# A change to a kernel

A Trainium2 kernel in raw Bass. Each change is traced through the code before it is run; then its result is given, and at the end why.

## The inputs

From the reference program:

~~~python
D_MODEL = 1024
BATCH = 1
SEQ = 256
DEPTH = 1
GLA_HEADS = 4
GLA_DK = D_MODEL // 16
GLA_DV = D_MODEL // 8
GLA_LOWRANK = 16
GLA_TAU = 16.0
GLA_CHUNK = 64
MOBA_HEADS = 4
MOBA_DH = 128
MOBA_BLOCK = 256
MOBA_TOPK = 3
MOBA_QCHUNK = 32
NUM_BUCKETS = 32
MAX_DISTANCE = 128
MAX_EXACT = NUM_BUCKETS // 2
D_FF = 2816
FFN_RES = 0.5
EPS = 1e-6
N_MOD = 9
GLA_QK_W = GLA_HEADS * GLA_DK
GLA_V_W = GLA_HEADS * GLA_DV
MOBA_W = MOBA_HEADS * MOBA_DH
IN_SIZES = (GLA_QK_W, GLA_QK_W, GLA_V_W, GLA_LOWRANK, GLA_V_W, MOBA_W, MOBA_W, MOBA_W, D_MODEL, D_MODEL)
IN_WIDTH = sum(IN_SIZES)
DEPTH_2 = 2
HEAD_DIM = 64
CONV_CH = 256
CONV_WIDTH = 3
HGRN_HEADS = 4
HGRN_DK = 64
HGRN_DV = 64
HGRN_QK = HGRN_HEADS * HGRN_DK
HGRN_WIDTH = HGRN_HEADS * HGRN_DV
CHUNK = 64
FOX_HEADS = 8
FOX_WIDTH = FOX_HEADS * HEAD_DIM
Q_BLOCK = 128
MIX_WIDTH = CONV_CH + HGRN_WIDTH + FOX_WIDTH
MIX_IN = sum(MIX_IN_SIZES)
MASK_VALUE = -1e30
_drawn_inputs = setup_inputs
def setup_inputs(seed=0):
    out = dict(first_inputs(seed))
    for name, value in second_inputs(seed + 1).items():
        if name != "x":
            out[name + "_2"] = value
    return out
def setup_inputs(seed=0):
    import zlib
    import numpy as np
    out = dict(_drawn_inputs(seed))
    spreads = {}
    factors = {'b_ada': 4.005,
     'norm_ff1': 4.383,
     'norm_mix': 2.799,
     'b_gla_lr': 5.848,
     'gla_norm': 6.442,
     'norm_ff2': 4.536,
     'ffn1_norm_2': 3.597,
     'hgrn_out_gain_2': 8.0,
     'fox_q_gain_2': 8.0,
     'fox_k_gain_2': 8.0,
     'ffn2_norm_2': 5.39}
    for name, (base, spread) in spreads.items():
        noise = np.random.default_rng([zlib.crc32(name.encode()), seed]).standard_normal(out[name].shape)
        drawn = base * np.exp(spread * noise) if base else spread * noise
        out[name] = __import__('jax').numpy.asarray(drawn.astype(out[name].dtype))
    for name, factor in factors.items():
        out[name] = (out[name] * factor).astype(out[name].dtype)
    return out
~~~

## The kernel

This version passes the check below. Parts that the changes do not touch are left out, as marked.

~~~python
from contextlib import ExitStack
import concourse.bass as bass
from concourse import mybir
import numpy as np
F32 = mybir.dt.float32
F32R = mybir.dt.float32r
U8 = mybir.dt.uint8
ALU = mybir.AluOpType
ACT = mybir.ActivationFunctionType
AX_X = mybir.AxisListType.X
P = 128
T = 256
TT = T // P
D = 1024
KD = D // P
F = 2816
KF = F // P
RING = 4
# ... lines 19 to 48 left out
def chunk_columns():
    cols, first = [], {}
    def add(name, counts):
        first[name] = len(cols)
        cols.extend(counts)
    def ffn(i):
        add(f"up{i}", [SLOT] * KF)
        add(f"down{i}", [KF // 2 * P] * (2 * KD))
    ffn(0)
    add("in0", [SLOT] * len(GLA_CHUNKS))
    add("branch", [KD * P] * KD)
    add("out0", [SLOT] * 4)
    ffn(1)
    for layer in (1, 2):
        ffn(2 * layer)
        add(f"in{layer}", [SLOT] * len(MIX_CHUNKS))
        add(f"out{layer}", [SLOT] * 4)
# ... lines 66 to 92 left out
C_IDENT, C_ANTI, C_HEAD, C_CAUSAL = 0, 128, 256, 384
# ... lines 94 to 118 left out
def build(nc, a, out):
    with ExitStack() as ctx:
        ctx.enter_context(nc.allow_non_contiguous_dma(reason="two vectors of a few elements"))
        def sb(name, shape, dt=F32):
            return ctx.enter_context(nc.sbuf_tensor(name, shape, dt))
        def sem(name):
            return ctx.enter_context(nc.semaphore(name))
# ... lines 126 to 142 left out
        sums, sq_pair = work[:, 0:2], work[:, 2:4]
# ... lines 144 to 151 left out
        ones = sb("ones", [P, P])
# ... lines 153 to 162 left out
        place_of_sq = ExitStack()
        negc_parts = place_of_sq.enter_context(nc.sbuf_tensor("negc_parts", [P, T], F32R))
        place_of_sq.close()
        sq = sb("sq", [P, T])
        stage = sq[:].rearrange("p (a c) -> p a c", a=2)
        rstd = sb("rstd", [P, T + TT])
        gain_f = sb("gain_f", [P, KD])
        wlr = sb("wlr", [P, KD, GLR_N])
        wlr_gain = sb("wlr_gain", [P, KD, GLR_N])
        ws = sb("ws", [P, 2, 2])
        wff = sb("wff", [P, 2, KD, FF_N])
        wgl = sb("wgl", [GLR_N, 256])
        rel = sb("rel", [NUM_BUCKETS, 4])
        fbias = sb("fbias", [8, 2])
        pick_parts = sb("pick_parts", [P, 8], F32R)
        ident_r = sb("ident_r", [P, P], F32R)
        causal_r = sb("causal_r", [P, P], F32R)
        lb = sb("lb", [P, 8])
        lbt = sb("lbt", [P, 12])
        st_max = sb("st_max", [P, 2, 8])
        scratch = nc.dram_tensor("bias_by_distance", [4, 384], F32)
        intra = sb("intra", [P, 8, P])
        level_mask = sb("level_mask", [P, len(LEVELS) - 1, P], U8)
        toe = sb("toe", [P, 4, T])
        toe_row = toe[0:4, 0:2].rearrange("p a t -> p (a t)")[:, 0:384]
        sumsq_f, sq_f = toe[:, 0:2], toe[:, 2:4]
        rstd_f = toe[:, 1]
        qk_sq = toe
        second = ExitStack()
        ada_second = second.enter_context(nc.sbuf_tensor("ada_second", [P, KD, 2, D // 2], F32))
        second.close()
        def ada_half(half_, k):
            if half_:
                return ada_second[:, k]
            at = (2, 3, RING + 2, RING + 3)[k // 2]
            return ada_first[:, at, k % 2 * D:(k % 2 + 1) * D].rearrange("p (a c) -> p a c", a=2)
        hidden = ExitStack()
        hhi = hidden.enter_context(nc.sbuf_tensor("hhi", [P, KF, T], F32R))
        hlo = hidden.enter_context(nc.sbuf_tensor("hlo", [P, KF, T], F32R))
        hidden.close()
        lv = sb("lv", [P, TT, 512])
        place_of_aq_ak = ExitStack()
        mix_hi = place_of_aq_ak.enter_context(nc.sbuf_tensor("mix_hi", [P, KD, T], F32R))
        place_of_aq_ak.close()
        aq = sb("aq", [P, 4, T])
        ak = sb("ak", [P, 4, T])
        av = sb("av", [P, TT, 512])
        gat = sb("gat", [P, 20, T])
# ... lines 211 to 219 stand in the diff
        prob_t = sb("prob_t", [P, 384])
        f_gate, f_log1p = [cross[0:8, 2 * i:2 * i + 2].rearrange("p a c -> p (a c)") for i in range(2)]
        negc = prob_t[0:8, 0:T]
        accs = ctx.enter_context(nc.psum_tensor("accs", [P, 1024], F32))
        psum = [ctx.enter_context(nc.psum_tensor(f"bank{i}", [P, 512], F32)) for i in range(2)]
        wide = ctx.enter_context(nc.psum_tensor("wide", [P, 1024], F32))
        ps_score = ctx.enter_context(nc.psum_tensor("ps_score", [P, 512], F32))
        ps_turn = ctx.enter_context(nc.psum_tensor("ps_turn", [P, 512], F32))
        acc = [accs[:, 0:512], accs[:, 512:1024]]
        ps_stat, ps_mod = psum
        def bank_pair(t):
            return (accs, wide)[t % 2][:].rearrange("p (a c) -> p a c", a=2)
        merged_hi = [hhi[:, (0, 2, 12, 14)[kk]:(0, 2, 12, 14)[kk] + 2] for kk in range(4)]
        merged_lo = [(hhi, hlo)[kk // 2][:, 16 + 2 * (kk % 2):18 + 2 * (kk % 2)] for kk in range(4)]
        ident = const[:, C_IDENT:C_IDENT + P]
        anti = const[:, C_ANTI:C_ANTI + P]
        same_head = const[:, C_HEAD:C_HEAD + P]
        causal = const[:, C_CAUSAL:C_CAUSAL + P]
        def pick(hd):
            return pick_parts[:, hd:hd + 1].to_broadcast([P, P])
        landed = [sem(f"landed{i}") for i in range(RING)]
        hi_ready = sem("hi_ready")
        lo_ready = sem("lo_ready")
        chunk_used = sem("chunk_used")
        evacuated = sem("evacuated")
        silu_ready = sem("silu_ready")
        hid_ready = sem("hid_ready")
        hhi_ready = sem("hhi_ready")
        hlo_ready = sem("hlo_ready")
        ada_landed = [sem(f"ada_landed{i}") for i in range(2)]
        early_landed = [sem(f"early_landed{i}") for i in range(2 * KD)]
        early_mod = sem("early_mod")
        early_step = sem("early_step")
# ... lines 253 to 258 stand in the diff
        consts = sem("consts")
        x_in = sem("x_in")
        set_up = sem("set_up")
        turned_a = sem("turned_a")
        vec_ready = sem("vec_ready")
        c_ready = sem("c_ready")
        x_turned = sem("x_turned")
        x_taken = sem("x_taken")
        mods = sem("mods")
        summed = sem("summed")
        squared, squared_f, pair_added, sum_clear = sem("squared"), sem("squared_f"), sem("pair_added"), sem("sum_clear")
        stat = sem("stat")
        rms = sem("rms")
        scaled = sem("scaled")
        ua_used = sem("ua_used")
        shift_parts = sem("shift_parts")
        wlr_scaled = sem("wlr_scaled")
        merged_ready = sem("merged_ready")
# ... lines 277 to 298 left out
        toe_psum, toe_sb, toe_out, toe_in = sem("toe_psum"), sem("toe_sb"), sem("toe_out"), sem("toe_in")
# ... lines 300 to 352 left out
        def tiles_of(tile, m, it=0, per=0):
# ... lines 354 to 356 left out
        def column(tile, m, it=0, per=0):
# ... lines 358 to 366 left out
        def out_bank(part, tt):
# ... lines 368 to 371 left out
            return ((ps_score, ps_turn), (ps_stat, ps_mod))[part - 1][tt]
        def score_bank(m, t):
            return ps_mod if m and t % 2 else ps_score
# ... lines 375 to 469 left out
        def _(pool):
            link = Chain(pool, pool_done)
            def ada_load(j, it=0):
                if j >= 2:
                    pool.wait_ge(ada_step, it * RING + j - 1)
# ... lines 475 to 498 left out
            def level_scale(m, l):
                s = LEVELS[l]
                dl, dr = halves(dec[:, l % 2], s)
                xl, xr = halves(xqk[:, l % 2], s)
# ... lines 503 to 508 left out
                nc.gpsimd.tensor_tensor(xr, halves(lq, s)[1], dr, ALU.mult).then_inc(xqk_ready, 1)
            def conv(m):
                x_, c_, b_, y, tmp = gat[:, 4:6], gat[:, 6:8], gat[:, 12:14], u[:, 0:2], gat[:, 10:12]
                pool.wait_ge(evacuated, 2 + UNIT[f"in{m}"] + [name for name, _, _ in MIX_CHUNKS].index("g12") + 1)
                link(nc.gpsimd.tensor_tensor(x_, x_, c_, ALU.mult))
                def tap(w, hp):
                    at = B_CONV + 6 * (m - 1) + 2 * w + hp
                    return vec_b[:, at:at + 1]
                for hp in range(2):
                    link(nc.gpsimd.tensor_scalar(y[:, hp], x_[:, hp], tap(2, hp), 1.0, ALU.mult, ALU.mult))
                for w, back in ((1, 1), (0, 2)):
                    for hp in range(2):
                        link(nc.gpsimd.tensor_scalar(tmp[:, hp], x_[:, hp], tap(w, hp), 1.0, ALU.mult, ALU.mult))
                    link(nc.gpsimd.tensor_tensor(y[:, :, back:T], y[:, :, back:T], tmp[:, :, 0:T - back], ALU.add))
                nc.gpsimd.tensor_tensor(y, y, b_, ALU.mult).then_inc(conv_ready, 1)
            def mixer(m):
                if m:
                    pool.wait_ge(evacuated, 2 + UNIT[f"up{2 * m}"] + 1)
                    nc.gpsimd.memset(in_turn[:], 0.0).then_inc(qz_clear, 1)
                for s in range(STEPS[m]):
                    if m == 0 and s == 2:
                        pool.wait_ge(mod_ready, 2 * (4 + 3))
                        nc.gpsimd.memset(intra[:], 0.0).then_inc(intra_clear, 1)
                    l = s - LIN_FIRST[m]
                    if 1 <= l < len(LEVELS):
                        level_scale(m, l - 1)
                    if 0 <= l < len(LEVELS) - 1:
                        level_diffs(m, l)
                    if m == 0 and 1 <= s < 2 * KD - 1:
                        ada_load(5 * KD + 1 + s)
                if m:
                    conv(m)
            pool.dma_start(const[:], a["shape_constants"]).then_inc(consts, 16)
            pool.wait_ge(early_step, KD + 4)
            ada_load(0)
            ada_load(1)
            pool.dma_start(mask_in, a["level_masks"]).then_inc(masks_in, 16)
            ada_load(2)
            ada_load(3)
            with pool.Fori(0, 4, 2) as it:
                for t in range(KD):
                    ada_load(4 + t, it)
            for t in range(2 * KD, KF):
# ... lines 552 to 557 left out
        def _(act):
# ... lines 559 to 606 left out
            def ffn(i):
# ... lines 608 to 626 left out
                if i == 0:
                    act.wait_ge(toe_sb, 1)
                    act.dma_start(scratch[:], toe_row).then_inc(toe_out, 16)
# ... lines 630 to 685 left out
            def mixer(m):
                n0, e0 = seg(f"in{m}")
                steps = STEPS[m]
                z, t_, l_ = gat[:, 8:10], gat[:, 4:6], gat[:, 6:8]
                w = LIN_DV[m] * 4 // P
                lin = u[:, LIN_AT[m]:LIN_AT[m] + w]
                xs = xqk[:].rearrange("p a b t -> p (a b) t")[:, 0:w]
                ds = dec.rearrange("p a b t -> p (a b) t")[:, 0:w]
                for s in range(steps):
# ... lines 695 to 698 left out
                    if s == (LIN_FIRST[m] - 1 if m else 1):
# ... lines 700 to 705 left out
                        if m:
                            link(nc.scalar.activation(gat[:, 12:14], z, ACT.Exp, scale=-1.0))
# ... lines 708 to 711 left out
                        if m:
                            for hp in range(2):
                                j = 2 * (m - 1) + hp
                                ins = nc.scalar.activation(gat[:, 14 + hp], gat[:, 12 + hp], ACT.Ln, bias=1.0,
# ... lines 716 to 753 left out
                    if m == 0 and s == LIN_OUT[m] + 2:
                        nc.scalar.activation(ds, gat[:, 0:w], ACT.Silu).then_inc(gate_sig, 1)
# ... lines 756 to 758 left out
                if m == 0:
                    act.wait_ge(evacuated, 2 + e0 + steps)
                    nc.scalar.activation(gat[:, 4:20], gat[:, 4:20], ACT.Sigmoid).then_inc(gate_sig, 1)
                else:
                    act.wait_ge(evacuated, 2 + e0 + steps)
                    nc.scalar.activation(ds, gat[:, 0:w], ACT.Silu).then_inc(gate_sig, 1)
# ... lines 765 to 802 left out
            act.wait_ge(toe_out, 16)
            act.dma_start(toe[:], bass.AP(scratch, 0, [[1, P], [384, 4], [1, T]])).then_inc(toe_in, 16)
# ... lines 805 to 817 left out
        def _(dve):
# ... lines 819 to 854 left out
            def norm(name, tiles=range(KD)):
                g, b = norm_gain(name)
                q = SPLITS.index("in0u" if name == "in0" else name)
                def low_part(k):
                    dve.wait_ge(uhi_ready, KD * q + k + 1)
                    nc.vector.scalar_tensor_tensor(out=ulo[:, k], in0=u[:, k], scalar=b[:, k:k + 1],
                                                   in1=uhi[:, k].bitcast(F32), op0=ALU.add, op1=ALU.subtract
# ... lines 862 to 868 left out
            def clear_sums(name):
# ... lines 870 to 873 left out
                nc.vector.memset(sums, 0.0).then_inc(sum_clear, 1)
                dve.wait_ge(sum_clear, n + 1)
            def add_pair(name, count, p, it=0, signal=True):
# ... lines 877 to 880 left out
                ins = nc.vector.tensor_tensor(sums, sums, sq_pair, ALU.add)
                if name == "final":
                    dve.wait_ge(squared_f, it * 2 + count)
                    ins = nc.vector.tensor_tensor(sumsq_f, sumsq_f, sq_f, ALU.add)
# ... lines 885 to 888 left out
            def fold():
                return nc.vector.tensor_tensor(sumsq[:], sums[:, 0], sums[:, 1], ALU.add)
            def sums_done(name):
                if name == "final":
                    link(nc.vector.tensor_tensor(sumsq_f[:, 0], sumsq_f[:, 0], sumsq_f[:, 1], ALU.add))
# ... lines 894 to 899 left out
            def final_norms():
                dve.wait_ge(stat_f, 1)
                link(nc.vector.tensor_scalar(sq_f[:, 0], ps_stat[:, 0:T], EPS, EPS * EPS * D, ALU.mult, ALU.add))
                nc.vector.tensor_tensor(sumsq_f[:, 0], ps_stat[:, T:2 * T], sq_f[:, 0], ALU.add).then_inc(mean_f, 1)
# ... lines 904 to 908 left out
            def early_sum_step(half_, k):
# ... lines 910 to 913 left out
                else:
                    dve.wait_ge(early_step, half_ * KD + k - first)
                    ins = nc.vector.scalar_tensor_tensor(out=dst, in0=ada_half(half_, k), scalar=c_act[:, k:k + 1],
                                                         in1=dst, op0=ALU.mult, op1=ALU.add)
                ins.then_inc(early_step, 1)
            def early_take(half_):
                def four(tile, at):
                    return tile[:, at:at + 2 * KD].rearrange("p (a k) -> p a k", a=2)[:, :, 4 * half_:4 * half_ + 4]
                g = gain[:, 0, 4 * half_:4 * half_ + 4]
                dve.wait_ge(early_mod, half_ + 1)
                link(nc.vector.tensor_tensor(four(mod, 0), four((ps_mod, ps_turn)[half_], 0), four(vec_a, A_ADA), ALU.add))
                link(nc.vector.tensor_scalar(g, four(mod, 0)[:, 1], 1.0, None, ALU.add))
                ins = nc.vector.tensor_tensor(g, g, vec_a[:, A_FF1 + 4 * half_:A_FF1 + 4 * half_ + 4], ALU.mult)
                if half_:
                    ins.then_inc(mods, 1)
                    dve.wait_ge(mods, 1)
                else:
                    link(ins)
            def ada_sum(j, it=0):
                k, g = j % KD, j // KD
                dst, w = piece_sums[g], ada_raw[:, j % 2]
                dve.wait_ge(ada_landed[j % 2], it * (16 * RING // 2) + 16 * (j // 2 + 1))
                if k == 0:
                    if g:
                        group_take(g - 1, it)
                    ins = nc.vector.tensor_scalar(dst, w, c_act[:, k:k + 1], None, ALU.mult)
                else:
                    dve.wait_ge(ada_step, it * RING + j)
# ... lines 942 to 947 stand in the diff
                    dst, bias = mod[:, lo:lo + KD], vec_a[:, A_ADA + lo:A_ADA + lo + KD]
                else:
                    dst = mod[:, bass.ds(it * RING + lo, KD)]
                    bias = vec_a[:, bass.ds(it * RING + A_ADA + lo, KD)]
                dve.wait_ge(mod_ready, it + 2 * (g + 3))
                nc.vector.tensor_tensor(dst, ps_mod[:, 0:KD], bias, ALU.add).then_inc(mod_taken, 1)
            def gain_make(j, at):
                link(nc.vector.tensor_scalar(gain[:, j], mod[:, (3 * j + 1) * KD:(3 * j + 2) * KD], 1.0, None, ALU.add))
                nc.vector.tensor_tensor(gain[:, j], gain[:, j], vec_a[:, at:at + 8], ALU.mult).then_inc(mods, 1)
            def ffn(i, first_scale=None):
                n0, e0 = seg(f"up{i}")
                def step(t, it=0):
                    g = it * RING + KF * i + t + 1
                    ps = acc[(e0 + t) % 2]
                    if i == 0:
                        dve.wait_ge(silu_ready, g)
                        nc.vector.tensor_tensor(hid[:, t % 2], silu[:, t % 2], ps[:, T:2 * T], ALU.mult
# ... lines 965 to 967 left out
                    else:
                        pair = gate_up[:, t % 2]
                        dve.wait_ge(chunk_used, it * RING + RING + n0 + t + 1)
                        if i == 1:
                            banks = bank_pair(t)
                            nc.vector.reduce_sum(ws[:, t % 2], banks[:, :, T:T + 2], AX_X)
# ... lines 974 to 982 left out
                        if i == 1:
                            ins = nc.vector.scalar_tensor_tensor(out=pair[:, 1], in0=pair[:, 1], scalar=ws[:, t % 2, 1:2],
                                                                 in1=pair[:, 0], op0=ALU.add, op1=ALU.mult)
                        else:
                            ins = nc.vector.tensor_tensor(pair[:, 1], pair[:, 0], pair[:, 1], ALU.mult)
                        ins.then_inc(hid_ready, 1)
                    dve.wait_ge(hhi_ready, g)
                    src = hid[:, t % 2] if i == 0 else gate_up[:, t % 2, 1]
                    nc.vector.tensor_tensor(tiles_of(hlo, t, it, RING), src, tiles_of(hhi, t, it, RING).bitcast(F32),
                                            ALU.subtract).then_inc(hlo_ready, 1)
                if i:
                    split_ahead(n0)
                    first_scale()
                    for t in range(RING):
                        step(t)
                    with dve.Fori(1, (KF - HI_LEAD) // RING) as it:
                        for t in range(RING):
                            step(t, it)
                    for t in range((KF - HI_LEAD) // RING * RING, KF):
                        step(t)
                else:
                    up_turns(dve, i, step)
                if i == 0:
                    dve.wait_ge(toe_psum, 1)
                    nc.vector.tensor_tensor(toe_row, ps_turn[0:4, 0:384], prob_t[0:4, :], ALU.add
                                            ).then_inc(toe_sb, 1)
                    dve.wait_ge(later, 16 * len(later_loads))
                    for l in range(2):
                        g = vec_b[:, B_MIX + 8 * l:B_MIX + 8 * l + 8].unsqueeze(2).to_broadcast([P, KD, FF_N])
                        nc.vector.tensor_tensor(wff[:, l], wff[:, l], g, ALU.mult).then_inc(wff_ready, 1)
                    dve.wait_ge(mod_taken, 1)
                    link(nc.vector.tensor_scalar(half[:, 0:8], mod[:, 2 * KD:3 * KD], 0.5, None, ALU.mult))
                n0, e0 = seg(f"down{i}")
                g = residual_gate(i)
                after = next_gain(f"down{i}")
                name = {0: "in0", 1: "final", 2: "in1", 3: "up4", 4: "in2"}.get(i)
                if name:
                    clear_sums(name)
                def down(t, it=0):
                    if t % 2 == 0:
                        split_ahead(n0 + t, it)
                        if i == 0:
                            ada_sum(2 + KF + t, it)
                    else:
# ... lines 1027 to 1040 left out
                        nc.vector.scalar_tensor_tensor(out=hm, in0=acc[(e0 + m) % 2][:, 0:T], scalar=gm, in1=hm,
                                                       op0=ALU.mult, op1=ALU.add).then_inc(evacuated, 1)
# ... lines 1043 to 1059 left out
            def log_gates(m):
                z, l_, la, t_ = gat[:, 8:10], gat[:, 6:8], gat[:, 10:12], gat[:, 4:6]
                dve.wait_ge(l_ready, [1, 2, 4][m])
                link(nc.vector.scalar_tensor_tensor(out=la, in0=z, scalar=0.0, in1=l_, op0=ALU.min, op1=ALU.subtract))
                if m:
                    dve.wait_ge(l_ready, 2 * m + 1)
                    link(nc.vector.tensor_tensor(la, la, gat[:, 14:16], ALU.add))
                for hp in range(2):
                    for tt in range(TT):
                        v = la[:, hp, tt * P:(tt + 1) * P]
                        ins = nc.vector.tensor_tensor_scan(bcum[:, hp, tt * P:(tt + 1) * P], v, v, 0.0, ALU.add, ALU.bypass)
                ins.then_inc(bcum_ready, 1)
                if m:
                    nc.vector.scalar_tensor_tensor(out=t_, in0=z, scalar=0.0, in1=l_, op0=ALU.max, op1=ALU.add
# ... lines 1074 to 1080 left out
            def forget_gates(m):
# ... lines 1082 to 1085 left out
                link(nc.vector.tensor_tensor_scan(negc, f_gate, f_gate, 0.0, ALU.add, ALU.bypass))
# ... lines 1087 to 1106 left out
            def softmax(m, t):
# ... lines 1108 to 1111 left out
                nc.vector.reduce_max(st[:, 0:1], ps[:, 0:P], AX_X)
                link(nc.vector.reduce_max(st[:, 1:2], ps[:, P:3 * P], AX_X))
# ... lines 1114 to 1145 left out
            def take(m, s):
# ... lines 1147 to 1161 left out
                else:
                    c = int(name[1:])
                    dst = gat[:, c:c + 2]
                if name == "g12" and m == 0:
                    v.wait_ge(mod_ready, 2 * (GROUPS + 2))
                if m == 0 and s < 2:
                    banks = bank_pair(s)
                    ins = v.reduce_sum(ws[:, s], banks[:, :, T:T + 2], AX_X)
# ... lines 1170 to 1206 left out
            def mixer(m):
# ... lines 1208 to 1210 left out
                xs = xqk[:].rearrange("p a b t -> p (a b) t")[:, 0:w]
                ds = dec.rearrange("p a b t -> p (a b) t")[:, 0:w]
                for s in range(STEPS[m]):
                    if m and s == 0:
                        split_lo(n0 + LO_LEAD)
                        scale_of(f"in{m}")
                        take(m, 0)
                        dve.wait_ge(f_ready, m)
                        link(nc.vector.tensor_tensor(f_gate, ps_score[0:8, 0:T], rstd[0:8, 0:T], ALU.mult))
                        nc.vector.tensor_scalar(f_gate, f_gate, fbias[:, m - 1:m], None, ALU.add
                                                ).then_inc(f_taken, 1)
                        continue
                    if m == 0 and s == 0:
                        split_lo(n0 + LO_LEAD)
                        root("in0")
                        take(0, 0)
                        dve.wait_ge(pe_glr, 1)
                        nc.vector.tensor_copy(ws_glr, ps_turn[0:GLR_N, T:T + 1])
                        link(nc.vector.tensor_tensor(glr, ps_turn[0:GLR_N, 0:T], rstd[0:GLR_N, 0:T], ALU.mult))
                        nc.vector.tensor_scalar(glr, glr, ws_glr, None, ALU.add).then_inc(dve_glr, 1)
                        norm("in0", range(4))
                        dve.wait_ge(pe_z, 1)
                        for hp in range(2):
                            ins = nc.vector.tensor_scalar(gat[:, 8 + hp], ps_score[:, hp * T:(hp + 1) * T],
                                                          vec_a[:, A_BGL + hp:A_BGL + hp + 1], None, ALU.add)
                        ins.then_inc(z_ready, 1)
                        norm("in0", range(4, KD))
                        ada_sum(5 * KD)
                        continue
                    if m and s == LIN_FIRST[m]:
                        log_gates(m)
                    if m and s in (Q_AT, K_AT):
                        dve.wait_ge(evacuated, 2 + e0 + s)
                        qk_square(m, aq if s == Q_AT else ak)
                    if m and s in (Q_AT + 1, K_AT + 1):
                        qk_norm(m, s == K_AT + 1)
                    for side in range(2):
                        att_phase(m, att_slot(m, s, side))
                        if m == 0 and s == 2 and side == 0:
                            log_gates(m)
                        if side == 0:
                            split_lo_half(n0 + s + LO_LEAD, 0)
                        if m and side == 0 and s == LIN_FIRST[m]:
                            keys(m)
                        if side == 0 and s == LIN_OUT[m] + (m == 0):
                            dve.wait_ge(lin_ready, m + 1)
                            nc.vector.tensor_copy(lin, wide[:, 0:w * T].rearrange("p (k t) -> p k t", t=T)
                                                  ).then_inc(lin_taken, 1)
                    if m and s == STEPS[m] - 1:
                        split_mixed_lo(m, PAIRS[m][:3])
                    take(m, s)
                    l = s - LIN_FIRST[m] - 1
                    if 0 <= l < len(LEVELS):
                        level_take(m, l)
                    split_lo_half(n0 + s + LO_LEAD, 1)
                    if m and s == LIN_FIRST[m]:
                        forget_gates(m)
                    if m == 0 and s == LIN_OUT[m] + 2:
                        lin_gate(m, lin, xs, ds)
                    if m == 0 and s < 2 * KD:
                        ada_sum(5 * KD + s)
                    if m == 0 and s == STEPS[m] - 2:
                        split_mixed_lo(m, range(4))
                if m:
                    split_ahead(FIRST[f"out{m}"])
                    lin_gate(m, lin, xs, ds)
                    split_mixed_lo(m, PAIRS[m][3:])
                if m == 0:
                    n0, e0 = seg("branch")
                    dve.wait_ge(gate_sig, 2)
                    for t in range(KD):
                        split_ahead(n0 + t)
                        if t in (3, 5, 7):
                            split_merged(t // 2 - 1)
                        ps = acc[(e0 + t) % 2]
                        dve.wait_ge(chunk_used, RING + n0 + t + 1)
                        nc.vector.tensor_tensor(u[:, t], ps[:, 0:T], gat[:, 4 + t], ALU.mult)
                        ins = nc.vector.tensor_tensor(silu[:, t % 2], ps[:, T:2 * T], gat[:, 12 + t], ALU.mult)
                        ins.then_inc(evacuated, 1)
                        dve.wait_ge(evacuated, 2 + e0 + t + 1)
                        ins = nc.vector.tensor_tensor(u[:, t], u[:, t], silu[:, t % 2], ALU.add)
# ... lines 1292 to 1295 left out
                if m == 0:
                    group_take(GROUPS - 1)
# ... lines 1298 to 1307 left out
                for t in range(4):
                    dve.wait_ge(chunk_used, RING + n0 + t + 1)
                    ps = acc[(e0 + t) % 2]
                    if m == 0:
                        for j in range(2):
                            g = mod[:, 5 * KD + 2 * t + j:5 * KD + 2 * t + j + 1]
                            ins = nc.vector.scalar_tensor_tensor(out=h[:, 2 * t + j], in0=ps[:, j * T:(j + 1) * T],
                                                                 scalar=g, in1=h[:, 2 * t + j],
                                                                 op0=ALU.mult, op1=ALU.add)
                    else:
                        ins = nc.vector.tensor_tensor(h[:, 2 * t:2 * t + 2], ps[:].rearrange("p (a t) -> p a t", a=2),
                                                      h[:, 2 * t:2 * t + 2], ALU.add)
                    ins.then_inc(evacuated, 1)
                    for k in (2 * t, 2 * t + 1):
                        gained_lo(SPLITS.index(FOLLOWS[f"out{m}"]), next_gain(f"out{m}"), k)
                    if t == 0 and m:
                        split_ahead(n0 + 1)
                    if t in (1, 2):
                        split_ahead(n0 + t + 1)
                    if t < 3:
                        add_pair(name, t + 1, t)
                add_pair(name, 4, 3, signal=False)
                sums_done(name)
            dve.sem_inc(lo_ready, RING)
            dve.sem_inc(evacuated, 2)
            for tile, value in ((ones, 1.0), (eps, EPS), (zero8, 0.0), (half8, 0.5)):
                nc.vector.memset(tile[:], value).then_inc(set_up, 1)
# ... lines 1335 to 1340 stand in the diff
            nc.vector.tensor_copy(vec_a[:, 0:A_ROWS], ps_score[:, 0:A_ROWS])
            ins = nc.vector.tensor_copy(vec_b[:, 0:B_ROWS], ps_score[:, P:P + B_ROWS])
            ins.then_inc(vec_ready, 1)
            dve.wait_ge(vec_ready, 1)
            link(nc.vector.tensor_scalar(vec_a[:, A_FQ:A_FQ + 2], vec_a[:, A_FQ:A_FQ + 2], ATT_DH[1] ** -0.5, None,
                                         ALU.mult))
            dve.wait_ge(c_ready, 1)
            for k in range(KD):
                early_sum_step(0, k)
            root("up0")
            for k in (DIRECT, DIRECT + 1):
                early_sum_step(1, k)
            split_lo(0)
            early_take(0)
            dve.wait_ge(x_taken, KD)
            norm("up0", range(4))
            for k in range(DIRECT + 2, KD):
                early_sum_step(1, k)
# ... lines 1359 to 1370 left out
            link(nc.vector.tensor_tensor(lbt[:, 8:10], lbt[:, 4:6], lbt[:, 6:8], ALU.add))
# ... lines 1372 to 1375 left out
            link(nc.vector.tensor_tensor(lb[:, 2:4], lbt[:, 0:2], lbt[:, 2:4], ALU.add))
            link(nc.vector.tensor_tensor(lb[:, 2:4], lb[:, 2:4], lbt[:, 0:2], ALU.subtract))
            link(nc.vector.tensor_scalar(lb[:, 0:4], lb[:, 0:4], 0.0, 1.0, ALU.max, ALU.min))
            link(nc.vector.tensor_scalar(lb[:, 4:8], lb[:, 0:4], -1.0, 1.0, ALU.mult, ALU.add))
# ... lines 1380 to 1388 left out
        def _(pe):
# ... lines 1390 to 1454 left out
                waits = KD * SPLITS.index("in0u")
                vh, vl = kview(whi, n % RING, KD, 256), kview(wlo, n % RING, KD, 256)
                for k in range(KD):
                    pe.wait_ge(ulo_ready, waits + k + 1)
                    for tt in range(TT):
                        c, d = slice(tt * P, (tt + 1) * P), dst[:, tt * 256:(tt + 1) * 256]
                        mm(d, uhi[:, k, c], vh[:, k], start=k == 0 and tt == 0, stop=False)
                        mm(d, uhi[:, k, c], vl[:, k], start=False, stop=False)
                        ins = mm(d, ulo[:, k, c], vh[:, k], start=False, stop=k == KD - 1 and tt == 1)
                return ins
            def token_tiles(n, dst, tiles):
                vh, vl = kview(whi, n % RING, KD, 256), kview(wlo, n % RING, KD, 256)
                for tt in tiles:
                    c = slice(tt * P, (tt + 1) * P)
                    for k in range(KD):
                        d = dst[:, tt * 256:(tt + 1) * 256]
                        mm(d, uhi[:, k, c], vh[:, k], start=k == 0, stop=False)
# ... lines 1472 to 1481 stand in the diff
            def early_tile(half_, k):
                pe.wait_ge(early_landed[half_ * KD + k], 16)
                for j in range(KD):
                    ins = mm(early_column(half_, j), ada_half(half_, k)[:, j // 4, j % 4 * P:(j % 4 + 1) * P], c_act[:, k:k + 1],
                             start=k == 0 and j == 0, stop=False)
            def early_group(half_):
                pe.wait_ge(early_step, KD if half_ == 0 else 2 * KD - DIRECT)
                for j in range(KD):
                    ins = mm(early_column(half_, j), early_sum[half_][:, j // 4, j % 4 * P:(j % 4 + 1) * P], ones[:, 0:1],
# ... lines 1491 to 1498 stand in the diff
                ins = mm(ps_stat[:, 0:T], ones[:], sumsq[:], start=True, stop=True)
                if i > 2:
                    for tt in range(TT):
                        ins = mm(ps_stat[:, T + tt:T + tt + 1], sumsq[:, tt * P:(tt + 1) * P], ones[:, 0:1],
                                 start=True, stop=True)
                ins.then_inc(stat, 1)
            def final_norms():
                pe.wait_ge(summed, 3)
                mm(ps_stat[:, 0:T], ones[:], sumsq[:], start=True, stop=True).then_inc(stat, 1)
                mm(ps_stat[:, T:2 * T], ones[:], sumsq_f[:, 0], start=True, stop=True).then_inc(stat_f, 1)
            def ffn(i, stats=None):
                n0, e0 = seg(f"up{i}")
                waits = KD * SPLITS.index(f"up{i}")
                def step(t, it=0):
                    if i == 0 and t % KD == KD - 1:
                        group_sum(t // KD, it)
                    chunk_in(n0 + t, it)
# ... lines 1516 to 1539 left out
                def down(t, it=0):
                    if i == 0 and t == 1:
                        group_sum(2, it)
# ... lines 1543 to 1564 left out
            def turn_out(part):
                ks = OUT_PARTS[part]
                pe.wait_ge(evacuated, 2 + UNIT["down5"] + ks[-1] + 1)
                for k in ks:
                    for tt in range(TT):
                        ins = nc.tensor.transpose(out_bank(part, tt)[:, (k - ks[0]) * P:(k - ks[0] + 1) * P],
                                                  h[:, k, tt * P:(tt + 1) * P], ident)
# ... lines 1572 to 1574 left out
            def level_scores(m, l):
# ... lines 1576 to 1581 left out
                for hd in range(4):
                    r, hp = slice(64 * (hd % 2), 64 * (hd % 2) + 64), hd // 2
                    key = xqk[:, l % 2] if s else lk
                    query = xqk[:, l % 2] if s else lq
# ... lines 1586 to 1614 left out
            def lin_norm(m):
                pe.wait_ge(lin_sq, m + 1)
                w = LIN_DV[m] * 4 // P
                xs = xqk[:].rearrange("p a b t -> p (a b t)")
                for j in range(w // 2):
                    ins = mm(wide[:, j * 512:(j + 1) * 512], ones[:] if m == 0 else same_head,
                             xs[:, j * 512:(j + 1) * 512], start=True, stop=True)
                ins.then_inc(lin_stat, 1)
            def att_scores(m, t):
# ... lines 1624 to 1636 left out
                for dst, qs, n in ((ps[:, 0:P], slice(0, P), P), (ps[:, P:3 * P], slice(P, T), T)):
                    mm(dst, q[:, qs], k[:, 0:n], start=True, stop=False)
                    if m == 0:
                        ins = mm(dst, anti, toe[:, t, T - n:T], start=False, stop=True)
# ... lines 1641 to 1644 left out
            def att_turn(m, t):
# ... lines 1646 to 1649 left out
                for j in range(3):
                    ins = nc.tensor.transpose(ps_turn[:, j * P:(j + 1) * P], prob[:, j * P:(j + 1) * P], ident)
# ... lines 1652 to 1663 left out
                mm(dst[:, P:T], vals[1], prob_t[:, 2 * P:3 * P], start=False, stop=True).then_inc(att_ready, 1)
            def att_phase(m, t):
                if t is None:
                    return
                if 0 <= t < ATT_HEADS[m]:
                    att_scores(m, t)
                if 1 <= t < ATT_HEADS[m] + 1:
                    att_turn(m, t - 1)
                if 2 <= t < ATT_HEADS[m] + 2:
                    att_out(m, t - 2)
            def qk_stat(m, j):
                c = 2 * (m - 1) + j
                for half_, ps in enumerate((ps_turn, ps_score)):
                    pe.wait_ge(qk_squared, 2 * c + half_ + 1)
                    mm(ps[:], same_head, qk_sq[:].rearrange("p k t -> p (k t)")[:, 512 * half_:512 * half_ + 512],
                       start=True, stop=True).then_inc(qk_summed, 1)
            def mixer(m):
                n0, e0 = seg(f"in{m}")
                waits = KD * SPLITS.index(f"in{m}")
                for s in range(STEPS[m]):
                    if m == 0 and s in (9, 17):
                        group_sum(4 + s // 8)
                    chunk_in(n0 + s)
                    bank_free(e0 + s)
                    dst = acc[(e0 + s) % 2]
                    if m == 0 and s == 0:
                        pe.wait_ge(shift_parts, 1)
                        shift_tiles(n0, bank_pair(0), e0, waits).then_inc(chunk_used, 1)
                        norm("in0")
                        pe.wait_ge(wlr_scaled, 1)
                        for k in range(KD):
                            mm(ps_turn[0:GLR_N, 0:T], wlr_gain[:, k], h[:, k], start=k == 0, stop=k == KD - 1)
                        shift = norm_gain("in0")[1]
                        for k in range(KD):
                            ins = mm(ps_turn[0:GLR_N, T:T + 1], wlr[:, k], shift[:, k:k + 1], start=k == 0, stop=k == KD - 1)
                        ins.then_inc(pe_glr, 1)
                        group_sum(4)
                    elif s == 0:
                        first_tiles(n0, dst, waits).then_inc(chunk_used, 1)
                        pe.wait_ge(wff_ready, 2)
                        for k in range(KD):
                            ins = mm(ps_score[0:FF_N, 0:T], wff[:, m - 1, k], h[:, k], start=k == 0, stop=k == KD - 1)
                        ins.then_inc(f_ready, 1)
                        norm(f"in{m}")
                    elif m == 0 and s == 1:
                        second_of_in0(n0 + 1)
                    elif m == 0 and s == 2:
                        third_of_in0(n0 + 2, dst).then_inc(chunk_used, 1)
                    for side in range(2):
                        if s < (1 if m else 3):
                            continue
                        if IN_CHUNKS[m][s][2] == "t":
                            ins = token_tiles(n0 + s, dst, [side])
                        else:
                            ins = feature_tiles(n0 + s, dst, [side], 256, KD)
                        if side:
                            ins.then_inc(chunk_used, 1)
                        att_phase(m, att_slot(m, s, side))
# ... lines 1722 to 1765 left out
            pe.sem_inc(chunk_used, RING)
# ... lines 1767 to 1773 left out
            pe.sem_inc(mod_ready, 4)
            pe.wait_ge(set_up, 4)
            for k in range(KD + 2):
                if k >= 2:
                    pe.wait_ge(x_taken, k - 1)
                if k < KD:
                    for tt in range(TT):
                        at = k % 2 * 512 + tt * P
                        ins = nc.tensor.transpose(wide[:, at:at + P],
                                                  xt[:, tt * D + k * P:tt * D + (k + 1) * P], ident)
                    ins.then_inc(x_turned, 1)
                if k >= 2:
                    ins = mm(ps_stat[:, 0:T], ones[:], x_sq[k - 2], start=k == 2, stop=k == KD + 1)
# ... lines 1787 to 1819 left out
~~~

## The check

Each version is built for the chip and then run in the instruction-level simulator with its race detector on. The run must end, and the outputs must be finite and agree with the reference within bounds. A version can fail by a data race, a semaphore race, a deadlock, NaN or inf, wrong values, a read of memory that it has not written, or a refusal by the build. The simulator fills memory that was never written with NaN and refuses most reads of bytes that still belong to an earlier tile.

## Change 1, to the kernel above

~~~diff
--- before.py
+++ after.py
@@ -211,9 +211,13 @@
         lq, lk = gat[:, 16:18], gat[:, 18:20]
         mask_in = gat[:, 16:20].rearrange("p a t -> p (a t)")
         early_sum = [toe[:].rearrange("p (a b) t -> p a (b t)", a=2), intra[:].rearrange("p (a b) c -> p a (b c)", a=2)]
+        quadrants = sb("quadrants", [P, 32])
+        in_block = sb("in_block", [P, KD, 4])
         piece_sums = [intra[:].rearrange("p a c -> p (a c)")] * 5 + [gat[:, 12:16].rearrange("p a t -> p (a t)")] * 2
         bcum = sb("bcum", [P, 2, T])
         xqk = sb("xqk", [P, 2, 2, T])
+        pieces_turned = [xqk[:].rearrange("p a b t -> p (a b t)")] * 5 + [gat[:, 4:8].rearrange("p a t -> p (a t)"),
+                                                                          xqk[:].rearrange("p a b t -> p (a b t)")]
         x_sq = [work[:, k] for k in range(4)] + [xqk[:, k // 2, k % 2] for k in range(4)]
         cross = sb("cross", [P, 4, P])
         prob = sb("prob", [P, 384])
@@ -253,6 +257,7 @@
         masks_in, later, intra_clear = sem("masks_in"), sem("later"), sem("intra_clear")
         wff_ready = sem("wff_ready")
         ada_step = sem("ada_step")
+        blocks_turned, blocks_added = sem("blocks_turned"), sem("blocks_added")
         mod_ready = sem("mod_ready")
         mod_taken = sem("mod_taken")
         small = sem("small")
@@ -942,6 +947,14 @@
                     ins = nc.vector.scalar_tensor_tensor(out=dst, in0=w, scalar=c_act[:, k:k + 1], in1=dst,
                                                          op0=ALU.mult, op1=ALU.add)
                 ins.then_inc(ada_step, 1)
+                if k == KD - 1:
+                    blocks_add(g, it)
+            def blocks_add(g, it=0):
+                dve.wait_ge(ada_step, it * RING + (g + 1) * KD)
+                nc.vector.transpose(pieces_turned[g], piece_sums[g]).then_inc(blocks_turned, 2)
+                dve.wait_ge(blocks_turned, it + 2 * (g + 1))
+                nc.vector.reduce_sum(in_block[:].rearrange("p k c -> p (k c)"),
+                                     pieces_turned[g].rearrange("p (b i) -> p b i", i=32), AX_X).then_inc(blocks_added, 2)
             def group_take(g, it=0):
                 lo = (2 + g) * KD
                 if isinstance(it, int):
@@ -1335,6 +1348,9 @@
             dve.wait_ge(consts, 16)
             nc.vector.tensor_tensor(pick_parts[:], const[:, C_IDENT:C_IDENT + 8], const[:, C_IDENT + 32:C_IDENT + 40],
                                     ALU.add)
+            link(nc.vector.tensor_tensor(quadrants[:], ident[:, 0:32], ident[:, 32:64], ALU.add))
+            link(nc.vector.tensor_tensor(quadrants[:], quadrants[:], ident[:, 64:96], ALU.add))
+            link(nc.vector.tensor_tensor(quadrants[:], quadrants[:], ident[:, 96:128], ALU.add))
             nc.vector.tensor_copy(ident_r[:], ident)
             nc.vector.tensor_copy(causal_r[:], causal).then_inc(set_up, 1)
             dve.wait_ge(turned_a, 1)
@@ -1472,10 +1488,6 @@
                         mm(d, uhi[:, k, c], vl[:, k], start=False, stop=False)
                         ins = mm(d, ulo[:, k, c], vh[:, k], start=False, stop=k == KD - 1)
                 return ins
-            def mod_vector(sums):
-                for j in range(KD):
-                    ins = mm(ps_mod[:, j:j + 1], sums[:, j * P:(j + 1) * P], ones[:, 0:1], start=True, stop=True)
-                ins.then_inc(mod_ready, 2)
             def early_column(half_, j):
                 at = j // 4 * KD + 4 * half_ + j % 4
                 return (ps_mod, ps_turn)[half_][:, at:at + 1]
@@ -1491,8 +1503,10 @@
                              start=half_ == 0, stop=half_ == 0 or j == KD - 1)
                 ins.then_inc(early_mod, 1)
             def group_sum(g, it=0):
-                pe.wait_ge(ada_step, it * RING + (g + 1) * KD)
-                mod_vector(piece_sums[g])
+                pe.wait_ge(blocks_added, it + 2 * (g + 1))
+                for c in range(4):
+                    ins = mm(ps_mod[32 * c:32 * c + 32, 0:KD], quadrants[:], in_block[:, :, c], start=True, stop=True)
+                ins.then_inc(mod_ready, 2)
             def norm(name):
                 i = STATS.index(name)
                 pe.wait_ge(summed, i + (i > 2))
~~~

### Trace

1. Hunks in order.
- Allocation: `quadrants` [P,32] and `in_block` [P,KD,4], 128 bytes per partition each, are placed after `gat` and before `bcum`. `pieces_turned` aliases `xqk` for groups 0 to 4 and 6, and `gat[:, 4:8]` for group 5.
- Semaphores `blocks_turned` and `blocks_added`.
- `ada_sum` calls the new `blocks_add` at `k == KD - 1`. It does a DVE transpose, then a reduce_sum into `in_block`.
- Setup: one write and two adds build `quadrants` from `ident`.
- `mod_vector` is removed (eight matmuls against `ones`).
- `group_sum` waits on `blocks_added` and runs four matmuls into `ps_mod[32*c:32*c+32, 0:KD]`.

2. Is the arithmetic right? The Trainium skill's VectorE page says that the DVE transpose works on independent 32x32 blocks. So turned[32q+r, 32b+i] = sums[32q+i, 32b+r]. `reduce_sum` over i leaves in_block[32q+r, b], with b = 4k+c. `quadrants[p, m]` is 1 where p mod 32 = m, so the matmul gives, at row 32c+m and column k, the whole sum of column 128k+32c+m. That is what `mod_vector` produced.

3. Are the four matmuls legal? K = 128 and M = 32, with outputs starting at partitions 0, 32, 64 and 96. Each `start=True` clears a different quadrant of the bank, so no group loses another's bits. The moving operand is 8 columns at step 4, in SBUF.

4. Do the counts meet? For it = 0, g = 0: `ada_step` must reach 8, `blocks_turned` reaches 2, `blocks_added` reaches 2. For it = 2, g = 0: 2*4+8 = 16, then 2+2 = 4. For g = 5: 48, 12, 12. `group_sum` uses the same `it + 2 * (g + 1)`. The only incrementer of each new semaphore is the DVE, in order, so no wait is met by a different increment.

5. Is the removed wait replaced? PE formerly waited for `ada_step` at `(g + 1) * KD`. `blocks_added` follows the DVE's own wait for that value, so it is at least as late. `in_block` is rewritten only after the next group's k = 0 call to `group_take`, which waits for `mod_ready`, and that is raised by PE's last read.

6. `quadrants` setup: each of its three instructions goes through `link`, and `ident` is covered by the wait on `consts`. The buffer is complete long before the first `blocks_added`.

7. Who else owns the bytes of the new buffers? The lines `hidden = ExitStack()`, `hhi`, `hlo`, `hidden.close()` give two tensors space and then release it, so the later `sb` calls land on the same addresses. Sizes per partition: `hhi` and `hlo` are 22*256*4 = 22528 each, 45056 in all.
From the same start: `lv` 4096 (0 to 4096), `aq` to 8192, `ak` to 12288 (`mix_hi` is released likewise and adds nothing), `av` to 16384, `gat` 20480 to 36864.
Now `quadrants` is 36864 to 36992, `in_block` to 37120, `bcum` 2048 to 39168, `xqk` 4096 to 43264. All lie below 45056.
The line order of the overlay is the same as the alias comments implied by names such as `place_of_aq_ak`, which exist for exactly this sharing.

8. In `hlo` terms, subtract 22528 and divide by 1024 bytes per tile. `quadrants` and `in_block` are the first 256 bytes of `hlo[:, 14]`. `xqk` runs from 16640 to 20736, which is tile 16 (from its byte 256) into tile 20.

9. Is `hlo` live while the new code runs? In `ffn(0)` every turn writes `tiles_of(hlo, t, it, RING)`, and the down product consumes these tiles. Groups 0 to 4 are finished in exactly that span: `down` calls `ada_sum(2 + KF + t, it)`, so 24 onward belongs to down, and pieces up to 23 precede it. Formerly `piece_sums` for these groups sat in `intra`, which is declared before `hidden` and lies outside the overlay; `ones` also lies outside. The earlier use of `xqk` as `x_sq` ends before `root("up0")` completes, before `hlo` has data.

10. First trips: group 0 is folded early in up, before tile 14 is written, so both `quadrants` and the scratch are sound. Middle: turn 14 of up writes `hlo[:, 14]` and so overwrites `quadrants`, which is never rebuilt. PE's read of `quadrants` for the second group stands near turn 15 (`t % KD == KD - 1`). Whether `group_take` orders it before the tile 14 write depends on the omitted place of `ada_sum` in the turn; that is not decided here.

11. Third group (pieces 16 to 23): if the turn folds piece t+2, this is at turn 21; in any case it is before PE's `group_sum(2)` in down. The transpose puts 4096 bytes over tiles 16 to 20 and the reduction puts 128 bytes over tile 14, after those tiles were made. PE multiplies by a `quadrants` made of residuals. This alone makes `mod` and the down product wrong.

12. Fourth group: piece 31 falls at t = 7 of down, and piece 39 at t = 15. The odd turns' `ada_sum` call is in omitted lines. The DVE then writes `xqk` and `in_block` while PE's down matmuls read `hlo`: chunks hold `KF // 2` = 11 tiles, so odd chunks should be the ones reading tiles 11 to 21. Does any wait hold the DVE until PE has finished with them? `blocks_add` waits only for `ada_step` and `blocks_turned`, both the DVE's own. A wait on `chunk_used` in the omitted lines could cover chunk 7, but tiles 16 to 20 are read again by chunks 9, 11, 13 and 15. To start chunk 9 PE needs its weights and a free bank, and two `acc` banks let it run ahead. But the printed `group_sum(2, it)` at `t == 1` of PE's `down` waits for `blocks_added`; if the omitted trips run it before chunk 9, it orders this write against those reads.

13. Remaining places: group 5 uses `gat[:, 4:8]` at s = 7, after `log_gates` at s = 2 has read `l_`. Group 6 returns to `xqk` at s = 15; the omitted `LIN_OUT` decides whether the linear branch is done by then. The `g12` wait still guards `gat[:, 12:16]`.

14. Weighing: the fold itself is right, but three of its buffers lie inside the live hidden tiles of the first feed-forward. Wrong values are certain on every order. Any DVE write not ordered against PE reads of `hlo` (or of `quadrants`) would occur during up and down, before any output is compared, so the race detector should speak first. Forecast: a data race, with wrong values as the alternative if the hidden waits happen to order everything.

Verdict before the run: it fails with a data race (chance of passing: 4 in 100).

### Result

The version read memory that it had not written, or went out of bounds.

~~~text
RuntimeError: Attempt to read data for sbuf tensor quadrants (id: 59) accessed memory that's potentially conflicting with
  - hlo (line 201, 
~~~

## Trying a fix

Steps 7 to 10 found it: `quadrants` (id 59) lies under `hlo`, the tensor in the message, which is cut after "line 201". The same fault reaches `in_block` and the turned pieces in `xqk`. All three need bytes outside `hidden`; each piece's own sum buffer can hold its transpose.

~~~diff
--- before.py
+++ after.py
@@ -189,4 +189,6 @@
         rstd_f = toe[:, 1]
         qk_sq = toe
+        quadrants = sb("quadrants", [P, 32])
+        in_block = sb("in_block", [P, KD, 4])
         second = ExitStack()
         ada_second = second.enter_context(nc.sbuf_tensor("ada_second", [P, KD, 2, D // 2], F32))
@@ -212,11 +214,7 @@
         mask_in = gat[:, 16:20].rearrange("p a t -> p (a t)")
         early_sum = [toe[:].rearrange("p (a b) t -> p a (b t)", a=2), intra[:].rearrange("p (a b) c -> p a (b c)", a=2)]
-        quadrants = sb("quadrants", [P, 32])
-        in_block = sb("in_block", [P, KD, 4])
         piece_sums = [intra[:].rearrange("p a c -> p (a c)")] * 5 + [gat[:, 12:16].rearrange("p a t -> p (a t)")] * 2
         bcum = sb("bcum", [P, 2, T])
         xqk = sb("xqk", [P, 2, 2, T])
-        pieces_turned = [xqk[:].rearrange("p a b t -> p (a b t)")] * 5 + [gat[:, 4:8].rearrange("p a t -> p (a t)"),
-                                                                          xqk[:].rearrange("p a b t -> p (a b t)")]
         x_sq = [work[:, k] for k in range(4)] + [xqk[:, k // 2, k % 2] for k in range(4)]
         cross = sb("cross", [P, 4, P])
@@ -952,8 +950,8 @@
             def blocks_add(g, it=0):
                 dve.wait_ge(ada_step, it * RING + (g + 1) * KD)
-                nc.vector.transpose(pieces_turned[g], piece_sums[g]).then_inc(blocks_turned, 2)
+                nc.vector.transpose(piece_sums[g], piece_sums[g]).then_inc(blocks_turned, 2)
                 dve.wait_ge(blocks_turned, it + 2 * (g + 1))
                 nc.vector.reduce_sum(in_block[:].rearrange("p k c -> p (k c)"),
-                                     pieces_turned[g].rearrange("p (b i) -> p b i", i=32), AX_X).then_inc(blocks_added, 2)
+                                     piece_sums[g].rearrange("p (b i) -> p b i", i=32), AX_X).then_inc(blocks_added, 2)
             def group_take(g, it=0):
                 lo = (2 + g) * KD
~~~

`quadrants` and `in_block` now precede `hidden`, with the same 256 bytes in total, and `xqk` is left to its old users. The sum buffer is rewritten only after `group_take`, the `g12` wait, or the Pool's wait for `mod_ready` at 14, so after the reduction. The main risk is the transpose onto its own input, whose handling no printed line shows; an overlay in left-out lines that reaches past `toe` is a smaller one. A pass is more likely than not. Chance of passing: 77 in 100.

The patched version stopped with an error in the simulator.

~~~text
RuntimeError: this transposing instruction writes a block's results over that block's input or a later one's, which is refused. Write the output to bytes that the input does not cover.
~~~

### A second try, on top of the first

The first fault no longer shows; the run stopped on the way in which that patch freed `xqk`. `transpose(piece_sums[g], piece_sums[g])` writes each 32-column block over its own input, which the message refuses. A repair must keep every output block off its own input and off later ones, without the live tiles under `hlo`. `toe` will not serve all groups: `toe_row` and its DMAs use it from the end of up. A 32-column buffer takes block 0; columns 32 to 1023 can then go to columns 0 to 991, where block b lands on block b - 1, already read. The first transpose must be waited for. With 1 per transpose and 1 per reduction, each semaphore still gains 2 per group.

~~~diff
--- before.py
+++ after.py
@@ -191,4 +191,5 @@
         quadrants = sb("quadrants", [P, 32])
         in_block = sb("in_block", [P, KD, 4])
+        first_block = sb("first_block", [P, 32])
         second = ExitStack()
         ada_second = second.enter_context(nc.sbuf_tensor("ada_second", [P, KD, 2, D // 2], F32))
@@ -950,8 +951,12 @@
             def blocks_add(g, it=0):
                 dve.wait_ge(ada_step, it * RING + (g + 1) * KD)
-                nc.vector.transpose(piece_sums[g], piece_sums[g]).then_inc(blocks_turned, 2)
+                nc.vector.transpose(first_block[:], piece_sums[g][:, 0:32]).then_inc(blocks_turned, 1)
+                dve.wait_ge(blocks_turned, it + 2 * g + 1)
+                nc.vector.transpose(piece_sums[g][:, 0:D - 32], piece_sums[g][:, 32:D]).then_inc(blocks_turned, 1)
                 dve.wait_ge(blocks_turned, it + 2 * (g + 1))
-                nc.vector.reduce_sum(in_block[:].rearrange("p k c -> p (k c)"),
-                                     piece_sums[g].rearrange("p (b i) -> p b i", i=32), AX_X).then_inc(blocks_added, 2)
+                totals = in_block[:].rearrange("p k c -> p (k c)")
+                nc.vector.reduce_sum(totals[:, 0:1], first_block[:], AX_X).then_inc(blocks_added, 1)
+                nc.vector.reduce_sum(totals[:, 1:32], piece_sums[g][:, 0:D - 32].rearrange("p (b i) -> p b i", i=32),
+                                     AX_X).then_inc(blocks_added, 1)
             def group_take(g, it=0):
                 lo = (2 + g) * KD
~~~

Each output block now covers only an input block already read, as the message's rule allows, and block 0 goes elsewhere. The waits follow as `it + 2 * g + 1` and `it + 2 * (g + 1)`, and PE starts after both reductions. `first_block` adds 128 bytes per partition, before `hidden`. A check stricter than the message's first sentence could still refuse the shifted overlap. A pass is the likelier outcome. Chance of passing: 73 in 100.

The patched version passed the check.

The run confirms that the three buffers off the hidden tiles and the one-block shift satisfy the check; the patched version was not run on a chip. The patch cures the fault and keeps the fold. It gives up the separate copy of the turned sums and takes one more buffer of 128 bytes per partition. Neither moving `in_block` and the turned pieces nor the extra wait was tested alone, so "must be waited for" in the second try is not proven.

## Why change 1 failed

The check decides the case: the simulator refuses most reads of bytes that belong to another tile by then, this one of `quadrants` among them. Before the change, `group_sum` read `ones` and the sums in `intra` for these groups, both outside the overlay.

A chip would be harmed: by the code's own layout the matmul would multiply by residuals, and `reduce_sum` into `in_block` would overwrite hidden values (not run).

The trace in hindsight. Steps 7, 8, 10 and 11 reached the cause with the right arithmetic; the error is in step 14. It says "the race detector should speak first", though step 11 had just followed PE reading `quadrants` after `hlo[:, 14]` was written. Such a read stops the run before any value is compared, and it needs no missing order. It should have ranked above the race supposed in step 12.

Step 12's write of `xqk` over `hlo` tiles 16 to 20 during the down product comes after the third `group_sum`: the `ada_sum` of piece 24 calls `group_take(2)`, which waits for the `mod_ready` that this `group_sum` raises, and the write follows piece 31. No run shows it, and the patched version turns the sums outside `xqk`. Step 7 also appeals to "alias comments" that are not printed; the sizes and the `close()` lines alone carry that step. Step 1 speaks of "one write and two adds" for `quadrants`; all three instructions are adds, the first of two slices of `ident`. This does not touch the verdict.

To carry over. When a change adds a buffer to a kernel that overlays tensors by closing an `ExitStack`, add up the bytes from the close to the new line, and check both directions: whether the buffer's contents, such as a constant built once, are read after a write to the overlaid tensor, and whether the buffer's own writes fall while that tensor is still to be read. Where such a read is certain to follow the other tensor's write, under this checker it is the failure to forecast ahead of a race that is only possible and comes later.
